# A change to a kernel

A Trainium2 kernel in raw Bass. Each change is traced through the code before it is run; then its result is given, and at the end why.

## The inputs

From the reference program:

~~~python
D_MODEL = 1024
BATCH = 1
SEQ = 512
DEPTH = 2
DEC_BATCH = 8
DEC_SEQ = 1
PAST_LEN = 4096
PAGE_SIZE = 128
N_EVEN = (DEPTH + 1) // 2
N_ODD = DEPTH // 2
GLA_HEADS = 4
GLA_DK = D_MODEL // 16
GLA_DV = D_MODEL // 8
GLA_RANK = 16
GLA_TAU = 16.0
RET_HEADS = 4
RET_DK = D_MODEL // 8
RET_DV = D_MODEL // 8
CHUNK = 64
CONV_W = 3
D_FF = D_MODEL * 11 // 4
ROPE_BASE = 10000.0
NORM_EPS = 1e-5
ALPHA = (2 * DEPTH) ** 0.25
BETA = (8 * DEPTH) ** -0.25
GLA_QK = GLA_HEADS * GLA_DK
GLA_V = GLA_HEADS * GLA_DV
RET_QK = RET_HEADS * RET_DK
RET_V = RET_HEADS * RET_DV
MIX_SPLITS = (GLA_QK, GLA_QK, GLA_V, GLA_RANK, GLA_V, RET_QK, RET_QK, RET_V, RET_V)
MIX_IN = sum(MIX_SPLITS)
MIX_V = GLA_V + RET_V
kernel_name = "gla_retnet_shortconv_convffn_deepnorm_step"
_drawn_inputs = setup_inputs
def setup_inputs(seed: int = 0) -> dict:
    key = jax.random.key(seed)
    ks = iter(jax.random.split(key, 32))
    def nrm(shape, scale):
        return jax.random.normal(next(ks), shape, jnp.float32) * scale
    return {
        "x_prompt": nrm((BATCH, SEQ, D_MODEL), 1.0),
        "x_sample": nrm((DEC_BATCH, DEC_SEQ, D_MODEL), 1.0),
        "state_gla": nrm((N_EVEN, DEC_BATCH, GLA_HEADS, GLA_DK, GLA_DV), 1.0),
        "state_ret": nrm((N_EVEN, DEC_BATCH, RET_HEADS, RET_DK, RET_DV), 1.0),
        "state_conv": nrm((N_ODD, DEC_BATCH, CONV_W - 1, D_MODEL), 1.0),
        "state_ffn": nrm((DEPTH, DEC_BATCH, CONV_W - 1, 2 * D_FF), 1.0),
        "w_mix_in": nrm((N_EVEN, D_MODEL, MIX_IN), D_MODEL ** -0.5),
        "w_gla_gate_up": nrm((N_EVEN, GLA_RANK, GLA_QK), GLA_RANK ** -0.5),
        "b_gla_gate": nrm((N_EVEN, GLA_QK), 0.01),
        "g_gla_norm": 1.0 + nrm((N_EVEN, GLA_DV), 0.01),
        "g_ret_norm": 1.0 + nrm((N_EVEN, RET_V), 0.01),
        "b_ret_norm": nrm((N_EVEN, RET_V), 0.01),
        "w_mix_out": nrm((N_EVEN, MIX_V, D_MODEL), BETA * MIX_V ** -0.5),
        "w_sc_in": nrm((N_ODD, D_MODEL, 3 * D_MODEL), D_MODEL ** -0.5),
        "w_sc_dw": nrm((N_ODD, CONV_W, D_MODEL), CONV_W ** -0.5),
        "b_sc_dw": nrm((N_ODD, D_MODEL), 0.01),
        "w_sc_out": nrm((N_ODD, D_MODEL, D_MODEL), BETA * D_MODEL ** -0.5),
        "ln1_g": 1.0 + nrm((DEPTH, D_MODEL), 0.01),
        "ln1_b": nrm((DEPTH, D_MODEL), 0.01),
        "w_ffn_in": nrm((DEPTH, D_MODEL, 2 * D_FF), D_MODEL ** -0.5),
        "w_ffn_dw": nrm((DEPTH, CONV_W, 2 * D_FF), CONV_W ** -0.5),
        "b_ffn_dw": nrm((DEPTH, 2 * D_FF), 0.01),
        "w_ffn_out": nrm((DEPTH, D_FF, D_MODEL), BETA * D_FF ** -0.5),
        "ln2_g": 1.0 + nrm((DEPTH, D_MODEL), 0.01),
        "ln2_b": nrm((DEPTH, D_MODEL), 0.01),
    }
def setup_inputs(seed=0):
    import zlib
    import numpy as np
    out = dict(_drawn_inputs(seed))
    spreads = {}
    factors = {'b_gla_gate': 8.0,
     'g_gla_norm': 26.389,
     'g_ret_norm': 28.154,
     'b_ret_norm': 29.071,
     'b_sc_dw': 48.714,
     'ln1_g': 3.63,
     'ln1_b': 3.747,
     'b_ffn_dw': 8.0,
     'ln2_g': 3.806,
     'ln2_b': 3.745}
    for name, (base, spread) in spreads.items():
        noise = np.random.default_rng([zlib.crc32(name.encode()), seed]).standard_normal(out[name].shape)
        drawn = base * np.exp(spread * noise) if base else spread * noise
        out[name] = __import__('jax').numpy.asarray(drawn.astype(out[name].dtype))
    for name, factor in factors.items():
        out[name] = (out[name] * factor).astype(out[name].dtype)
    return out
~~~

## The kernel

This version passes the check below. Parts that the changes do not touch are left out, as marked.

~~~python
from contextlib import ExitStack
import numpy as np
import concourse.bass as bass
from concourse import mybir
from concourse.alu_op_type import AluOpType as ALU
ACT = mybir.ActivationFunctionType
F32 = mybir.dt.float32
F32R = mybir.dt.float32r
U8 = mybir.dt.uint8
AX_X = mybir.AxisListType.X
P = 128
D = 1024
KD = D // P
T = 512
NS = 8
N = T + NS
HA = 256
FF = 2816
NF = FF // P
NU = 2 * NF
CW = 3
GH, GDK, DV, RH, RDK = 4, 64, 128, 4, 128
RANK = 16
C = 128
# ... lines 25 to 35 left out
NZ = sum(n for _, _, n in PARTS)
# ... lines 37 to 63 left out
def build(nc, x_prompt, x_sample, state_gla, state_ret, state_conv, state_ffn, w_mix_in, w_gla_gate_up,
# ... lines 65 to 69 left out
    base = nc.sbuf_base
    base += -base % 64
    room = nc.sbuf_usable_end - base - 64
    at = [base]
    def place(name, shape, dt, offset=None):
        n = int(np.prod(shape[1:])) * (1 if dt == U8 else 4)
        o = at[0] if offset is None else offset
        if offset is None:
            at[0] += n + -n % 64
        assert at[0] <= base + room and o + n <= base + room
        return nc.alloc_sbuf_tensor_at(name, shape, dt, offset=o)
    with ctx:
        slab = ctx.enter_context(nc.sbuf_tensor("slab", [P, room // 4], F32))
        B = 4 * N
        x32 = place("x32", [P, KD, N], F32)
        x_hi = place("x_hi", [P, KD, N], F32R)
        x_lo = place("x_lo", [P, KD, N], F32R)
        H = at[0]
        h_hi = place("h_hi", [P, NF, N], F32R, H)
        h_lo = place("h_lo", [P, NF, N], F32R, H + NF * B)
        at[0] = H + 2 * NF * B
        w_raw = place("w_raw", [P, 2, KD, 256], F32)
        w_hi = place("w_hi", [P, 2, KD, 256], F32R)
        w_lo = place("w_lo", [P, 2, KD, 256], F32R)
# ... lines 94 to 96 left out
        past_ffn = place("past_ffn", [P, DEPTH, NS, NU], F32)
        past_conv = place("past_conv", [P, NS, KD], F32)
        w_up = place("w_up", [RANK, 2 * P], F32, at[0])
        last_rows = place("last_rows", [P, NU, 2 + NS], F32)
# ... lines 101 to 128 left out
        s_rows0 = place("s_rows0", [NU, 2 * NS, P], F32, H + 34 * B + 2560)
        past_t = slot("past_t", 22, [P, NS, NU])
        a_lr = place("a_lr", [RANK, N], F32, H + 24 * B)
        mask_rows = slot("mask_rows", 40, [P, LEVELS + 1, P])
        shared = at[0]
        masks = place("masks", [P, LEVELS + 1, P], U8)
        decay = place("decay", [P, 2 * RH * C + RH], F32)
        samp = place("samp", [P, 2, NS, DV], F32)
        s_rows1 = place("s_rows1", [NU, 2 * NS, P], F32, at[0] - 8192)
        state = place("state", [P, 2, 4, DV], F32)
        state_g = place("state_g", [P, NC, 2, DV], F32, at[0] - 4096)
        tok_s = place("tok_s", [NS, 8, P], F32)
        v_blk = place("v_blk", [NS, NS, DV], F32)
        s_rows2 = place("s_rows2", [2 * NS, KD, P], F32, at[0] - 4096)
        e_last = place("e_last", [P, 2, NC], F32)
        a_samp = place("a_samp", [P, 2, NS], F32)
        inv = place("inv", [P, KD, 5], F32)
        end_att = at[0]
        at[0] = shared
        tmp = place("tmp", [P, 8, N], F32)
        row_out = place("row_out", [NU, 2 + NS, P], F32)
        ln_sum = place("ln_sum", [P, N], F32)
        ln_inv = place("ln_inv", [P, 2, 5], F32)
        ln_var = place("ln_var", [P, 3, 5], F32)
# ... lines 153 to 158 stand in the diff
            return ps_t[0:rows, b * 512 + lo:b * 512 + lo + n]
        def acc(slot):
            o = slot * 1024 + 256
            return ps_t[:, o:o + N]
        HALVES = [(0, HA), (HA, N)]
        def acc_half(slot, half):
            lo, hi = HALVES[half]
            o = slot * 1024 + 256
            return ps_t[:, o + lo:o + hi]
        made = {}
        def sem(name):
            if name not in made:
                made[name] = ctx.enter_context(nc.semaphore(name))
            return made[name]
        def bc(ap, dim, n):
            a = ap.unsqueeze(dim)
            return a.broadcast_to([*a.shape[:dim], n, *a.shape[dim + 1:]])
        def wsrc(w, k0, k, c0, c):
            return w[k0 * P:(k0 + k) * P, c0:c0 + c].rearrange("(k p) c -> p k c", p=P)
        units = [(w_mix_in[0], 0, KD, A_LR, P)]
        z_of = [None]
# ... lines 180 to 183 left out
        U_MIXOUT = len(units)
        units += [(w_mix_out[0], 0, KD, 256 * j, 256) for j in range(4)]
        U_IN, U_OUT = [0, 0], [0, 0]
        def ffn_units(l):
            U_IN[l] = len(units)
            for j in range(NF // 2):
                units.append((w_ffn_in[l], 0, KD, 256 * j, 256))
                units.append((w_ffn_in[l], 0, KD, FF + 256 * j, 256))
            U_OUT[l] = len(units)
            for j in range(4):
                for k0, k in K_GROUPS:
                    units.append((w_ffn_out[l], k0, k, 256 * j, 256))
        K_GROUPS = [(0, 8), (8, 8), (16, 6)]
        ffn_units(0)
        U_SCIN = len(units)
# ... lines 199 to 201 left out
        U_SCOUT = len(units)
        units += [(w_sc_out[0], 0, KD, 256 * j, 256) for j in range(4)]
        ffn_units(1)
        n_units = len(units)
# ... lines 206 to 208 left out
        Q_OUT = [Q_IN[0] + NU, 0]
# ... lines 210 to 212 left out
        Q_OUT[1] = Q_IN[1] + NU
        raw_loaded = [sem("raw_loaded0"), sem("raw_loaded1")]
        hi_made, lo_made = sem("hi_made"), sem("lo_made")
        tile0_done, unit_used, acc_free = sem("tile0_done"), sem("unit_used"), sem("acc_free")
        PR_MIXIN = 1
        PR_MIXOUT = PR_MIXIN + NZ // 2
        PR_IN = [PR_MIXOUT + 4, 0]
        PR_OUT = [PR_IN[0] + NF, 0]
        PR_SCIN = PR_OUT[0] + 4
        PR_SCOUT = PR_SCIN + 12
        PR_IN[1] = PR_SCOUT + 4
        PR_OUT[1] = PR_IN[1] + NF
        def load_unit(e, u):
            w, k0, k, c0, c = units[u]
            if u >= 2:
                e.wait_ge(lo_made, u - 1)
            e.dma_start(w_raw[:, u % 2, 0:k, 0:c],
                        w[k0 * P:(k0 + k) * P, c0:c0 + c].rearrange("(k p) c -> p k c", p=P)
                        ).then_inc(raw_loaded[u % 2], 16)
        def make_hi(e, u, par, loaded, k=KD, c=256):
            e.wait_ge(raw_loaded[par], loaded)
            if not (isinstance(u, int) and u < 2):
                e.wait_ge(unit_used, u - 1)
            e.activation(w_hi[:, par, 0:k, 0:c], w_raw[:, par, 0:k, 0:c], ACT.Copy).then_inc(hi_made, 1)
        def make_lo(e, u, par, k=KD, c=256):
            e.wait_ge(hi_made, u + 1)
            e.tensor_tensor(w_lo[:, par, 0:k, 0:c], w_raw[:, par, 0:k, 0:c],
                            w_hi[:, par, 0:k, 0:c].bitcast(F32), ALU.subtract).then_inc(lo_made, 1)
        def stage_hi(e, u):
            if u < n_units:
                make_hi(e, u, u % 2, 16 * (u // 2 + 1), units[u][2], units[u][4])
        def stage_lo(e, u):
            if u < n_units:
                make_lo(e, u, u % 2, units[u][2], units[u][4])
        def mm_tile(e, par, f, ks, xh, xl, first=True, last=True):
            for half, (lo, hi) in enumerate(HALVES):
                out = acc_half(f, half)
                for i, k in enumerate(ks):
                    wh = w_hi[:, par, i, f * P:(f + 1) * P]
                    wl = w_lo[:, par, i, f * P:(f + 1) * P]
                    e.matmul(out, wh, xh[:, k, lo:hi], start=(first and i == 0), stop=False)
                    e.matmul(out, wh, xl[:, k, lo:hi], start=False, stop=False)
                    mm = e.matmul(out, wl, xh[:, k, lo:hi], start=False, stop=(last and i == len(ks) - 1))
            return mm
        def mm_units(e, u, pr, n, par, xh, xl):
            for j in range(n):
                e.wait_ge(lo_made, u + j + 1)
                for f, done in enumerate((tile0_done, unit_used)):
                    e.wait_ge(acc_free, 2 * (pr + j) + f - 1)
                    mm_tile(e, (par + j) % 2, f, range(KD), xh, xl).then_inc(done, 1)
        def acc_wait(e, pr, u, f):
            if f == 0:
                e.wait_ge(tile0_done, pr)
            else:
                e.wait_ge(unit_used, u + 1)
        def vec(g, col, n=1):
            return vecs[:, g, col:col + n]
        def ffn_vec(l, j, tile):
            return vecs[:, 2 * l + j // 2, bass.ds((j % 2) * NU + tile, 1)]
# ... lines 272 to 276 left out
        def _(e):
# ... lines 278 to 286 left out
            for l in range(DEPTH):
                for j in range(4):
                    src = w_ffn_dw[l, j] if j < 3 else b_ffn_dw[l]
                    rows(2 * l + j // 2, (j % 2) * NU, src.rearrange("(t p) -> t p", p=P))
            for r, src in ((COL_LN1G, ln1_g), (COL_LN1B, ln1_b), (COL_LN2G, ln2_g), (COL_LN2B, ln2_b),
                           (COL_SCW, w_sc_dw[0]), (COL_SCB, b_sc_dw), (COL_BG, b_gla_gate),
                           (COL_GG, g_gla_norm), (COL_GR, g_ret_norm), (COL_BR, b_ret_norm)):
                rows(V_LN, r, src.rearrange("l (t p) -> (l t) p", p=P))
            for l, dst in ((0, s_rows0), (1, s_rows1)):
                e.dma_start(dst[:, :, :], state_ffn[l].rearrange("b j (t p) -> t (b j) p", p=P)
                            ).then_inc(sem("states_loaded"), 16)
            e.dma_start(s_rows2[:, :, :], state_conv[0].rearrange("b j (t p) -> (b j) t p", p=P)
                        ).then_inc(sem("states_loaded"), 16)
            e.dma_start(decay[:, :], c_decay).then_inc(sem("tables_loaded"), 16)
            e.dma_start(w_up[:, :], w_gla_gate_up[0]).then_inc(sem("tables_loaded"), 16)
            for l in range(DEPTH):
                e.dma_start(ffn_s[l, :, 0, :], state_ffn[l, :, 1, :]).then_inc(stored, 16)
            e.dma_start(conv_s[0, :, 0, :], state_conv[0, :, 1, :]).then_inc(stored, 16)
            n_stored[0] += 3
            e.wait_ge(sem("x_turned"), 8)
            e.dma_start(mask_rows[:, :, :], c_masks).then_inc(sem("tables_loaded"), 16)
            e.dma_start(rot[:, :, :], c_rotary).then_inc(sem("rot_loaded"), 16)
            def store_rows(n, tiles, p_dst, s_dst):
                e.wait_ge(sem("rows_out"), n)
                e.dma_start(p_dst.rearrange("n (t p) -> t n p", p=P), row_out[0:tiles, 0:2, :]
# ... lines 312 to 327 stand in the diff
                dst = y_prompt[0, j * P:(j + 1) * P, :] if j < 4 else y_sample[:, 0, :]
                e.dma_start(dst, y_tok[0:P if j < 4 else NS, j % 2, :]).then_inc(sem("y_stored%d" % (j % 2)), 16)
            e.wait_ge(stored, 16 * n_stored[0])
            e.wait_ge(sem("rows_stored"), 96)
            e.wait_ge(sem("y_stored0"), 48)
            e.wait_ge(sem("y_stored1"), 32)
        @block.tensor
        def _(e):
            e.wait_ge(sem("x_loaded"), 48)
            for f in range(KD):
                if f >= 4:
                    e.wait_ge(sem("x_copied"), f - 3)
                for j in range(5):
                    n = P if j < 4 else NS
                    o = (f % 4) * 1024 + 256 + j * P
                    tr = e.transpose(ps_t[:, o:o + n], x_tok[0:n, j, f * P:(f + 1) * P], ident[0:n, 0:n])
                tr.then_inc(sem("x_turned"), 1)
            e.wait_ge(sem("x_copied"), KD)
            e.wait_ge(sem("x_made"), KD)
            e.wait_ge(lo_made, 1)
            mm_tile(e, 0, 0, range(KD), x_hi, x_lo).then_inc(unit_used, 1)
            e.wait_ge(sem("vec_loaded"), 18 * 16)
            for g in range(5):
                n = 2 * NU if g < V_LN else N_V
# ... lines 352 to 357 left out
            for l, src in enumerate((s_rows0, s_rows1)):
                if l:
                    e.wait_ge(sem("past_made"), 2)
                for r in range(2 * NS):
                    tr = e.transpose(bank(5 + r // 8, P, (r % 8) * NU, NU), src[:, r, :], ident[0:NU, 0:NU])
                tr.then_inc(sem("past_turned"), 1)
            def unit_tile(u, f):
                if f == 0:
                    e.wait_ge(lo_made, u + 1)
                e.wait_ge(acc_free, 2 * u + f - 1)
                mm_tile(e, u % 2, f, range(KD), x_hi, x_lo).then_inc((tile0_done, unit_used)[f], 1)
# ... lines 369 to 373 left out
            for g in range(2):
                for half, (lo, hi) in enumerate(HALVES):
                    mm = e.matmul(acc_half(2 + g, half), w_up[:, g * P:(g + 1) * P], a_lr[:, lo:hi], start=True, stop=True)
            mm.then_inc(sem("gate_summed"), 1)
            unit_tile(2, 0)
            unit_tile(2, 1)
            def level(n):
# ... lines 381 to 386 left out
                for h in range(GH):
                    p = slice((h % 2) * GDK, (h % 2 + 1) * GDK)
                    for c in range(NC):
                        t = slice(c * C, (c + 1) * C)
                        k, q = (k_t, q_t) if n else (k_g, q_g)
                        mm = e.matmul(bank(4 + h, P, c * C, C), k[p, h // 2, t], q[p, h // 2, t], start=True, stop=True)
                mm.then_inc(sem("level_summed"), 1)
# ... lines 394 to 406 left out
            def gla_increments(cs):
                e.wait_ge(sem("gk_copied"), 1)
                for c in cs:
                    if c >= 2:
                        e.wait_ge(sem("gla_state"), c - 1)
                    for g in range(2):
                        mm = e.matmul(bank(6 + c % 2, P, g * 256, 256), k_tok[:, c, g * P:(g + 1) * P],
                                      v_tok[:, c, g * 256:(g + 1) * 256], start=True, stop=True)
                    mm.then_inc(sem("gla_inc"), 1)
            def gla_outputs():
                e.wait_ge(sem("gq_decayed"), 1)
                e.wait_ge(sem("gla_state"), NC)
                for h in range(GH):
                    p = slice((h % 2) * GDK, (h % 2 + 1) * GDK)
                    for c in range(NC):
                        t = slice(c * C, (c + 1) * C)
                        out = bank(4 + h, P, c * C, C)
                        mm = e.matmul(out, v_tok[:, c, h * DV:(h + 1) * DV], sc[:, h, t], start=True, stop=(c == 0))
                        if c:
                            mm = e.matmul(out, state_g[p, c - 1, h // 2, :], q_t[p, h // 2, t], start=False, stop=True)
                mm.then_inc(sem("gla_out"), 1)
            def ret_scores():
                e.wait_ge(sem("gla_copied"), 1)
                e.wait_ge(sem("rotated"), 2 * RH)
                for h in range(RH):
                    for c in range(NC):
                        t = slice(c * C, (c + 1) * C)
                        mm = e.matmul(bank(4 + h, P, c * C, C), k_r[:, h, t], q_r[:, h, t], start=True, stop=True)
                mm.then_inc(sem("rs_summed"), 1)
# ... lines 436 to 448 left out
            def ret_values():
                e.wait_ge(sem("gs_copied"), 1)
                e.wait_ge(acc_free, 2 * 11)
# ... lines 452 to 455 left out
            def ret_chunks(cs):
                e.wait_ge(sem("rv_copied"), 1)
                for c in cs:
# ... lines 459 to 461 left out
                    for h in range(RH):
                        mm = e.matmul(bank(6 + c % 2, P, h * DV, DV), k_tok[:, c, h * RDK:(h + 1) * RDK],
                                      v_tok[:, c, h * DV:(h + 1) * DV], start=True, stop=True)
                    mm.then_inc(sem("ret_inc"), 1)
# ... lines 466 to 469 left out
                    for h in range(RH):
                        out = bank(4 + c % 2, P, h * C, C)
                        mm = e.matmul(out, v_tok[:, c, h * DV:(h + 1) * DV], sc[:, h, t], start=True, stop=(c == 0))
                        if c:
                            mm = e.matmul(out, state[:, (c - 1) % 2, h, :], q_dec[:, h, t], start=False, stop=True)
                    mm.then_inc(sem("ret_out"), 1)
# ... lines 476 to 482 left out
            def outer(i):
# ... lines 484 to 487 left out
                for h in ((2 * i, 2 * i + 1) if i < 2 else (i + 2,)):
                    e.wait_ge(sem("v_blk_made"), h + 1)
                    for half in range(2):
                        rhs = v_blocks[h % 2][:, 4 * half:4 * half + 4, :]
                        if i < 2:
                            j = h % 2
                            mm = e.matmul(ps_t[j * GDK:(j + 1) * GDK, (b + half) * 512:(b + half + 1) * 512],
                                          tok_s[:, i, j * GDK:(j + 1) * GDK], rhs, start=True, stop=True)
                        else:
                            mm = e.matmul(bank(b + half), tok_r[:, i - 2, :], rhs, start=True, stop=True)
                    mm.then_inc(sem("outer_summed"), 1)
            def sample_out(i):
                b = 4 + 2 * (i % 2)
                e.wait_ge(sem("samp_made"), i + 1)
                if i < 2:
                    for j in range(2):
                        p = slice(j * GDK, (j + 1) * GDK)
                        for s in range(NS):
                            mm = e.matmul(bank(b + j, P, s, 1), samp[p, i, s, :], q_g[p, i, T + s:T + s + 1], start=True, stop=True)
                else:
                    for s in range(NS):
                        mm = e.matmul(bank(b, P, s, 1), samp[:, i % 2, s, :], q_r[:, i - 2, T + s:T + s + 1], start=True, stop=True)
                mm.then_inc(sem("samp_read"), 1)
# ... lines 511 to 517 left out
            for n, pieces in enumerate(between):
# ... lines 519 to 524 left out
            def token_sums(out, squares, start=True, stop=True):
                for j in range(5):
                    t0 = j * P if j < 4 else N - P
                    mm = e.matmul(out[:, j:j + 1], squares[:, t0:t0 + P], ones[:, 0:1], start=(start and j == 0), stop=stop,
                                  skip_group_check=True)
                return mm
            def spread(slot_, inv_):
                for j in range(5):
                    n = P if j < 4 else NS
                    o = slot_ * 1024 + 256 + j * P
                    mm = e.matmul(ps_t[:, o:o + n], inv_[:, j:j + 1].broadcast_to([P, P]), ident[:, P - n:P],
                                  start=True, stop=True)
                return mm
            e.wait_ge(acc_free, 2 * PR_MIXOUT)
            for grp in range(2):
                if grp:
                    e.wait_ge(sem("samp_out"), 2 + RH)
                for h in range(4 * grp, 4 * grp + 4):
                    if grp:
# ... lines 544 to 547 left out
                        for half, (lo, hi) in enumerate(HALVES):
                            mm = e.matmul(acc_half(0, half), ones[:, :], o_att[h][:, lo:hi], start=True, stop=True)
                        mm.then_inc(sem("hn_mean"), 1)
                    e.wait_ge(sem("hn_squared"), h + 1)
                    token_sums(bank(4, P, 8 * h, 5), sq[:, h % 2, :]).then_inc(sem("hn_var"), 1)
                e.wait_ge(sem("hn_inv"), grp + 1)
                for h in range(4 * grp, 4 * grp + 4):
                    if h >= 2:
                        e.wait_ge(sem("hn_scaled"), h - 1)
                    spread(h % 2, inv[:, h, :]).then_inc(sem("hn_spread"), 1)
            def ln_shift(n):
                e.wait_ge(sem("ln_summed"), n + 1)
                for half, (lo, hi) in enumerate(HALVES):
                    mm = e.matmul(acc_half(2, half), ones[:, :], ln_sum[:, lo:hi], start=True, stop=True)
                mm.then_inc(sem("ln_mean"), 1)
            def ln_sums(n):
                e.wait_ge(sem("ln_added"), (KD - 2) * (n + 1))
                token_sums(bank(7, P, 0, 5), ln_s1, True, False)
                token_sums(bank(6, P, 0, 5), ln_s2, True, False)
                e.wait_ge(sem("ln_centered"), KD * (n + 1))
                token_sums(bank(7, P, 0, 5), x32[:, KD - 1, :], False).then_inc(sem("ln_var"), 1)
                e.wait_ge(sem("ln_squared"), KD * (n + 1))
                token_sums(bank(6, P, 0, 5), ln_sq[:, (KD - 1) % 4, :], False).then_inc(sem("ln_var"), 1)
                e.wait_ge(sem("ln_inverse"), 2 * n + 1)
# ... lines 572 to 593 stand in the diff
                                    if n:
# ... lines 595 to 631 stand in the diff
                n = P if j < 4 else NS
                if j >= 2:
                    e.wait_ge(sem("y_out"), j - 1)
                for f in range(KD):
                    tr = e.transpose(bank(2 * (j % 2) + f // 4, n, (f % 4) * P, P), x32[:, f, j * P:j * P + n], ident[:, :])
                tr.then_inc(sem("y_turned"), 1)
        @block.gpsimd
        def _(e):
            def load_stage(i):
                if i < 2:
                    for j in range(2):
                        e.dma_start(samp[j * GDK:(j + 1) * GDK, i, :, :],
                                    state_gla[0, :, 2 * i + j].rearrange("b d v -> d b v")
                                    ).then_inc(sem("samp_loaded%d" % (i % 2)), 16)
                else:
                    for b in (slice(0, NS // 2), slice(NS // 2, NS)):
                        e.dma_start(samp[:, i % 2, b, :], state_ret[0, b, i - 2].rearrange("b d v -> d b v")
                                    ).then_inc(sem("samp_loaded%d" % (i % 2)), 16)
            def blocks(h):
                if h >= 2:
                    e.wait_ge(sem("outer_summed"), h - 1)
                v = tok_s[:, 4 + h, :] if h < GH else tok_r[:, h, :]
# ... lines 654 to 690 left out
            for n in range(2 * DEPTH):
# ... lines 692 to 700 left out
                for f in range(KD):
                    if n < 2 * DEPTH - 1:
                        e.wait_ge(sem("x_hi_made"), KD * (n + 1) + f + 1)
                        e.tensor_tensor(x_lo[:, f, :], x32[:, f, :], x_hi[:, f, :].bitcast(F32), ALU.subtract
                                        ).then_inc(sem("x_made"), 1)
        @block.scalar
        def _(e):
# ... lines 708 to 712 left out
            for f in range(KD):
                e.wait_ge(sem("x_copied"), f + 1)
                e.activation(x_hi[:, f, :], x32[:, f, :], ACT.Copy).then_inc(sem("x_hi_made"), 1)
            stage_hi(e, 0)
            stage_hi(e, 1)
            e.wait_ge(unit_used, 1)
            link(e.activation(a_lr[:, :], acc(0)[0:RANK, :], ACT.Copy))
            e.activation(a_samp[0:1, 0, 0:1], a_lr[0:1, 0:1], ACT.Copy).then_inc(acc_free, 1)
            e.activation(a_samp[0:1, 0, 1:2], a_lr[0:1, 0:1], ACT.Copy).then_inc(acc_free, 1)
            def tile_out(u, f):
                name, j = z_of[u]
                acc_wait(e, u, u, f)
                e.activation(zt[name][:, j + f, :], acc(f), ACT.Silu if name in ("r_g", "g_r") else ACT.Copy
                             ).then_inc(acc_free, 1)
# ... lines 727 to 742 left out
            def copy_blocks(n):
# ... lines 744 to 746 left out
                for s in range(0, C, 2 * h):
                    ins = e.activation(scores[s:s + h, :, s + h:s + 2 * h], sums[s:s + h, :, s + h:s + 2 * h], ACT.Copy)
# ... lines 749 to 753 left out
            def gla_values():
                e.wait_ge(sem("gv_turned"), 1)
                for c in range(NC):
                    ins = e.activation(v_tok[:, c, :], bank(4 + c), ACT.Copy)
                ins.then_inc(sem("gv_copied"), 1)
            def gla_keys():
                e.wait_ge(sem("gk_turned"), 1)
                for c in range(NC):
                    ins = e.activation(k_tok[:, c, 0:256], bank(4 + c // 2, P, (c % 2) * 256, 256), ACT.Copy)
                ins.then_inc(sem("gk_copied"), 1)
            def gla_outputs():
                e.wait_ge(sem("gla_out"), 1)
                for h in range(GH):
                    ins = e.activation(o_att[h][:, 0:T], bank(4 + h), ACT.Copy)
                ins.then_inc(sem("gla_copied"), 1)
            def gla_samples():
                e.wait_ge(sem("gs_turned"), 1)
                e.activation(tok_s[:, 0:2, :], bank(4, NS, 0, 256), ACT.Copy)
                e.activation(tok_s[:, 4:8, :], bank(5, NS), ACT.Copy).then_inc(sem("gs_copied"), 1)
            def ret_values():
                e.wait_ge(sem("rv_turned"), 1)
                for c in range(NC):
                    ins = e.activation(v_tok[:, c, :], bank(4 + c), ACT.Copy)
                ins.then_inc(sem("rv_copied"), 1)
            def ret_outputs(cs):
                for c in cs:
                    e.wait_ge(sem("ret_out"), c + 1)
                    e.activation(v_r[:, :, c * C:(c + 1) * C], bank(4 + c % 2).rearrange("p (h t) -> p h t", h=RH), ACT.Copy
                                 ).then_inc(sem("ret_copied"), 1)
            def ret_samples():
                e.wait_ge(sem("rs_turned"), 1)
                e.activation(tok_r[:, 0:4, :], bank(6, NS), ACT.Copy, scale=RDK ** -0.5)
                e.activation(tok_r[:, 4:8, :], bank(7, NS), ACT.Copy).then_inc(sem("rs_copied"), 1)
            def sample_out(i):
                b = 4 + 2 * (i % 2)
                e.wait_ge(sem("samp_read"), i + 1)
                for j in range(2 if i < 2 else 1):
                    ins = e.activation(o_att[2 * i + j if i < 2 else i + 2][:, T:N], bank(b + j, P, 0, NS), ACT.Copy)
# ... lines 792 to 798 left out
            for n, pieces in enumerate(after):
# ... lines 800 to 805 left out
                    decay_exp(0)
                if n == 16:
                    e.wait_ge(sem("gla_out"), 1)
                if n == 20:
                    e.wait_ge(sem("ret_out"), NC)
                tile_out(u, f)
                for piece in pieces:
                    piece()
            sample_out(4)
            sample_out(5)
            for grp in range(2):
                for h in range(4 * grp, 4 * grp + 4):
                    if grp:
                        e.wait_ge(sem("hn_centered"), h - GH + 1)
                    if h >= 2:
                        e.wait_ge(sem("hn_var"), h - 1)
                    e.activation(sq[:, h % 2, :], o_att[h], ACT.Square).then_inc(sem("hn_squared"), 1)
                e.wait_ge(sem("hn_var"), 4 * grp + 4)
                e.activation(inv[:, 4 * grp:4 * grp + 4, :],
                             bank(4, P, 32 * grp, 32).rearrange("p (h j) -> p h j", h=4)[:, :, 0:5],
                             ACT.Sqrt, bias=eps[:, :], scale=1.0 / DV).then_inc(sem("hn_root"), 1)
# ... lines 827 to 832 stand in the diff
                        e.wait_ge(sem(name), count)
                def squares(tiles):
                    for t in tiles:
                        e.wait_ge(sem("ln_centered"), KD * n + t + 1)
                        if t >= 5:
                            e.wait_ge(sem("ln_added"), (KD - 2) * n + t - 4)
                        elif t == 4:
                            e.wait_ge(sem("ln_added"), (KD - 2) * n + 1)
# ... lines 841 to 846 stand in the diff
                squares(range(5, KD))
                e.wait_ge(sem("ln_varied"), n + 1)
                e.activation(ln_inv[:, 0, :], ln_var[:, 2, :], ACT.Sqrt, bias=eps[:, :]).then_inc(sem("ln_root"), 1)
                for f in range(KD):
                    e.wait_ge(sem("ln_scaled"), KD * n + f + 1)
                    ins = e.activation(x32[:, f, :], x32[:, f, :], ACT.Identity, bias=vec(g, col_b + f), scale=vec(g, col_g + f))
                    if last:
                        ins.then_inc(sem("x_final"), 1)
# ... lines 855 to 868 stand in the diff
                with e.Fori(0, NF // 2) as i:
                    for s in range(2):
                        make_hi(e, u + 2 * i + s + 1, (u + s + 1) % 2, 16 * ((u + s + 1) // 2 + 1) + 16 * i)
                        if s == 0:
                            e.wait_ge(sem("mul_done"), NF * l + 2 * i + 1)
                        for f in range(2):
                            tile = NF * s + 2 * i + f
                            acc_wait(e, pr + 2 * i + s, u + 2 * i + s, f)
                            e.activation(tmp[:, 2 * s + f, :], acc(f), ACT.Identity,
                                         bias=ffn_vec(l, 3, tile), scale=ffn_vec(l, 2, tile))
                            e.activation(last_rows[:, bass.ds(tile, 1), :], acc(f)[:, T - 2:N].unsqueeze(1), ACT.Copy
                                         ).then_inc(sem("t_made"), 1)
                            if s == 0:
                                continue
                            e.wait_ge(acc_free, 2 * (pr + 2 * i + 1) + f + 1)
                            e.activation(tmp[:, 4 + f, :], tmp[:, 2 + f, :], ACT.Silu).then_inc(sem("silu_done"), 1)
# ... lines 885 to 891 stand in the diff
            for j in range(4):
                for part in range(3):
                    u, pr = U_SCIN + 3 * j + part, PR_SCIN + 3 * j + part
                    stage_hi(e, u + 1)
                    for f in range(2):
                        if part < 2:
                            if part == 0 and j:
                                e.wait_ge(sem("sc_gated"), 2 * j)
                            acc_wait(e, pr, u, f)
                            e.activation(tmp[:, 2 * part + f, :], acc(f), ACT.Copy).then_inc(acc_free, 1)
                        else:
                            e.wait_ge(acc_free, 2 * pr + f + 1)
                            e.activation(tmp[:, 6 + f, :], tmp[:, 4 + f, :], ACT.Identity,
                                         bias=vec(V_LN, COL_SCB + 2 * j + f), scale=vec(V_LN, COL_SCW + 2 * KD + 2 * j + f))
                            e.activation(last_rows[:, 2 * j + f, :], tmp[:, 4 + f, T - 2:N], ACT.Copy
                                         ).then_inc(sem("ch_rows"), 1)
# ... lines 908 to 914 stand in the diff
                n = P if j < 4 else NS
                e.wait_ge(sem("y_turned"), j + 1)
                if j >= 2:
                    e.wait_ge(sem("y_stored%d" % (j % 2)), 16 * (j // 2))
                e.activation(y_tok[0:n, j % 2, 0:512], bank(2 * (j % 2), n), ACT.Copy)
                e.activation(y_tok[0:n, j % 2, 512:D], bank(2 * (j % 2) + 1, n), ACT.Copy).then_inc(sem("y_out"), 1)
        @block.vector
        def _(e):
            step = [0]
            def link(ins):
                step[0] += 1
                ins.then_inc(sem("vec_step"), 1)
                e.wait_ge(sem("vec_step"), step[0])
            def split_x(f, n):
                e.wait_ge(sem("x_hi_made"), n)
                e.tensor_tensor(x_lo[:, f, :], x32[:, f, :], x_hi[:, f, :].bitcast(F32), ALU.subtract
                                ).then_inc(sem("x_made"), 1)
            e.memset(ones[:, :], 1.0)
            link(e.memset(eps[:, :], EPS))
            for f in range(KD):
                e.wait_ge(sem("x_turned"), f + 1)
# ... lines 936 to 943 left out
            for g in range(5):
                n = 2 * NU if g < V_LN else N_V
# ... lines 946 to 958 left out
            for l in range(DEPTH):
                e.wait_ge(sem("past_turned"), l + 2)
                for half in range(2):
                    b = slice(4 * half, 4 * half + 4)
                    rows = bank(5 + half, P, 0, 8 * NU).rearrange("p (b j t) -> p b j t", b=4, j=2)
                    for j, out in ((0, past_ffn[:, l, b, :]), (1, scratch[:, b, :])):
                        w = vecs[:, 2 * l, j * NU:(j + 1) * NU]
# ... lines 966 to 1041 left out
            def rotate(x, tiles, u):
                e.wait_ge(sem("rot_loaded"), 16)
                for h in tiles:
                    e.wait_ge(acc_free, 2 * (u + h // 2) + h % 2 + 1)
# ... lines 1046 to 1108 left out
            for n, pieces in enumerate(steps):
                if n % 2 == 0:
                    stage_lo(e, 4 + n // 2)
                if n == 0:
                    e.wait_ge(acc_free, 2 * 3)
# ... lines 1114 to 1121 left out
            for grp in range(2):
# ... lines 1123 to 1139 left out
                for h in range(4 * grp, 4 * grp + 4):
                    e.wait_ge(sem("h_hi_made"), h + 1)
                    e.tensor_tensor(h_lo[:, h, :], o_att[h], h_hi[:, h, :].bitcast(F32), ALU.subtract
                                    ).then_inc(sem("h_made"), 1)
            def residual(n, u, pr, per):
                for j in range(4):
                    for g in range(per):
                        stage_lo(e, u + per * j + g + 1)
                    for f in range(2):
                        t = 2 * j + f
                        acc_wait(e, pr + j, u + per * j + per - 1, f)
                        if t > KD // 2:
                            e.tensor_tensor(x32[:, t, :], x32[:, t, :], acc(f), ALU.add).then_inc(sem("ln_centered"), 1)
                            e.wait_ge(sem("ln_centered"), KD * n + t + 1)
                            e.memset(ones_one[:, :], 1.0).then_inc(acc_free, 1)
                            continue
                        e.scalar_tensor_tensor(x32[:, t, :], x32[:, t, :], ALPHA, acc(f), ALU.mult, ALU.add
                                               ).then_inc(acc_free, 1)
                        e.wait_ge(acc_free, 2 * (pr + j) + f + 1)
# ... lines 1159 to 1188 left out
            def ffn(l):
                u, pr = U_IN[l], PR_IN[l]
                with e.Fori(0, NF // 2) as i:
                    for s in range(2):
                        make_lo(e, u + 2 * i + s + 1, (u + s + 1) % 2)
                        for f in range(2):
                            tile = NF * s + 2 * i + f
                            n = NU * l + 4 * i + 2 * s + f
                            t = tmp[:, 2 * s + f, :]
                            e.wait_ge(sem("t_made"), n + 1)
# ... lines 1199 to 1202 left out
                            e.scalar_tensor_tensor(t[:, 2:T], acc(f)[:, 0:T - 2], ffn_vec(l, 0, tile), t[:, 2:T],
                                                   ALU.mult, ALU.add).then_inc(acc_free, 1)
                            if s == 0:
                                continue
                            e.wait_ge(sem("silu_done"), NF * l + 2 * i + f + 1)
                            e.tensor_tensor(tmp[:, 6 + f, :], tmp[:, 4 + f, :], tmp[:, f, :], ALU.mult).then_inc(sem("mul_done"), 1)
                            e.wait_ge(sem("h_hi_made"), KD * (l + 1) + NF * l + 2 * i + f + 1)
                            e.tensor_tensor(h_lo[:, bass.ds(2 * i + f, 1), :], tmp[:, 6 + f:7 + f, :],
                                            h_hi[:, bass.ds(2 * i + f, 1), :].bitcast(F32), ALU.subtract).then_inc(sem("h_made"), 1)
                residual(2 * l + 1, U_OUT[l], PR_OUT[l], 3)
# ... lines 1213 to 1215 left out
            residual(0, U_MIXOUT, PR_MIXOUT, 1)
# ... lines 1217 to 1219 left out
            for j in range(4):
                for part in range(3):
                    u, pr = U_SCIN + 3 * j + part, PR_SCIN + 3 * j + part
                    stage_lo(e, u + 1)
                    if part == 2:
                        for f in range(2):
                            acc_wait(e, pr, u, f)
                            e.wait_ge(acc_free, 2 * pr)
                            if j:
                                e.wait_ge(sem("h_hi_made"), KD + NF + 2 * j)
                            e.tensor_tensor(tmp[:, 4 + f, :], acc(f), tmp[:, 2 + f, :], ALU.mult).then_inc(acc_free, 1)
                for f in range(2):
                    t = 2 * j + f
                    y, ch = tmp[:, 6 + f, :], tmp[:, 4 + f, :]
                    e.wait_ge(sem("ch_rows"), t + 1)
# ... lines 1235 to 1238 left out
                for f in range(2):
                    t = 2 * j + f
                    e.wait_ge(sem("h_hi_made"), KD + NF + t + 1)
                    e.tensor_tensor(h_lo[:, t, :], tmp[:, 6 + f, :], h_hi[:, t, :].bitcast(F32), ALU.subtract
                                    ).then_inc(sem("h_made"), 1)
            residual(2, U_SCOUT, PR_SCOUT, 1)
# ... lines 1245 to 1267 left out
~~~

## The check

Each version is built for the chip and then run in the instruction-level simulator with its race detector on. The run must end, and the outputs must be finite and agree with the reference within bounds. A version can fail by a data race, a semaphore race, a deadlock, NaN or inf, wrong values, a read of memory that it has not written, or a refusal by the build. The simulator fills memory that was never written with NaN and refuses most reads of bytes that still belong to an earlier tile.

## Change 1, to the kernel above

~~~diff
--- before.py
+++ after.py
@@ -153,6 +153,7 @@
         ln_sq, ln_s1, ln_s2 = tmp[:, 0:4, :], tmp[:, 4, :], tmp[:, 5, :]
         y_tok = place("y_tok", [P, 2, D], F32, H)
         at[0] = max(at[0], end_att)
+        print("FREE", base + room - at[0], end_att-at[0])
         ps_t = ctx.enter_context(nc.psum_tensor("ps", [P, 8 * 512], F32))
         ps = ps_t[:, :]
         def bank(b, rows=P, lo=0, n=512):
@@ -312,16 +313,16 @@
                             ).then_inc(sem("rows_stored"), 16)
                 e.dma_start(s_dst.rearrange("b (t p) -> t b p", p=P), row_out[0:tiles, 2:2 + NS, :]
                             ).then_inc(sem("rows_stored"), 16)
-            for u in range(2, U_OUT[0] + 3):
+            for u in range(2, U_OUT[0] + 8):
                 load_unit(e, u)
             store_rows(1, NU, ffn_p[0, 0], ffn_s[0, :, 1, :])
-            for u in range(U_OUT[0] + 3, U_SCOUT + 3):
+            for u in range(U_OUT[0] + 8, U_SCOUT + 4):
                 load_unit(e, u)
             store_rows(2, KD, conv_p[0, 0], conv_s[0, :, 1, :])
-            for u in range(U_SCOUT + 3, U_OUT[1] + 3):
+            for u in range(U_SCOUT + 4, U_OUT[1] + 8):
                 load_unit(e, u)
             store_rows(3, NU, ffn_p[1, 0], ffn_s[1, :, 1, :])
-            for u in range(U_OUT[1] + 3, n_units):
+            for u in range(U_OUT[1] + 8, n_units):
                 load_unit(e, u)
             for j in range(5):
                 e.wait_ge(sem("y_out"), j + 1)
@@ -572,22 +573,44 @@
                 spread(3, ln_inv[:, 0, :]).then_inc(sem("ln_spread"), 1)
                 e.wait_ge(sem("ln_inverse"), 2 * n + 2)
                 spread(2, ln_inv[:, 1, :]).then_inc(sem("ln_spread"), 1)
-            def turn_rows(n, tiles, ready):
-                e.wait_ge(*ready)
+            def turn_rows(n):
+                tiles = KD if n == 2 else NU
+                e.wait_ge(*((sem("ch_rows"), KD) if n == 2 else (sem("t_made"), NU * (n // 2 + 1))))
                 for r in range(2 + NS):
                     tr = e.transpose(bank(4 + r // 4, tiles, (r % 4) * P, P), last_rows[:, 0:tiles, r], ident[:, :])
                 tr.then_inc(sem("rows_turned"), 1)
-            def project_out(pr, u, kgroups, n, xh, xl):
+            def first_unit(u, pr, made, count, xh, xl):
+                e.wait_ge(lo_made, u + 1)
+                e.wait_ge(acc_free, 2 * pr)
+                for k in range(KD):
+                    e.wait_ge(made, count + k + 1)
+                    for f, done in enumerate((tile0_done, unit_used)):
+                        for half, (lo, hi) in enumerate(HALVES):
+                            wh, wl = (w[:, u % 2, k, f * P:(f + 1) * P] for w in (w_hi, w_lo))
+                            e.matmul(acc_half(f, half), wh, xh[:, k, lo:hi], start=(k == 0), stop=False)
+                            e.matmul(acc_half(f, half), wh, xl[:, k, lo:hi], start=False, stop=False)
+                            mm = e.matmul(acc_half(f, half), wl, xh[:, k, lo:hi], start=False, stop=(k == KD - 1))
+                        if k == KD - 1:
+                            mm.then_inc(done, 1)
+            def project_out(pr, u, kgroups, n, xh, xl, count):
                 per = len(kgroups)
-                for j in range(4):
+                if n == 0:
+                    e.wait_ge(sem("h_made"), KD)
+                if per == 1:
+                    first_unit(u, pr, sem("h_made"), count, xh, xl)
+                for j in range(per == 1, 4):
                     for g, (k0, k) in enumerate(kgroups):
                         e.wait_ge(lo_made, u + per * j + g + 1)
+                        if j == 0:
+                            e.wait_ge(sem("h_made"), count + k0 + k)
                         for f in range(2):
                             if g == 0:
                                 e.wait_ge(acc_free, 2 * (pr + j) + f - 1)
                             mm = mm_tile(e, (u + per * j + g) % 2, f, range(k0, k0 + k), xh, xl, g == 0, g == per - 1)
                             if f == 1:
                                 mm.then_inc(unit_used, 1)
+                                if j == 1 and g == 0 and n:
+                                    turn_rows(n)
                             elif g == per - 1:
                                 mm.then_inc(tile0_done, 1)
                                 if j == 2:
@@ -595,37 +618,19 @@
                                         e.wait_ge(sem("rows_out"), n)
                                     ln_shift(n)
                 ln_sums(n)
-            def first_unit(u, pr, n):
-                e.wait_ge(lo_made, u + 1)
-                e.wait_ge(acc_free, 2 * pr)
-                for k in range(KD):
-                    e.wait_ge(sem("x_made"), KD * (n + 1) + k + 1)
-                    for f, done in enumerate((tile0_done, unit_used)):
-                        for half, (lo, hi) in enumerate(HALVES):
-                            wh, wl = (w[:, u % 2, k, f * P:(f + 1) * P] for w in (w_hi, w_lo))
-                            e.matmul(acc_half(f, half), wh, x_hi[:, k, lo:hi], start=(k == 0), stop=False)
-                            e.matmul(acc_half(f, half), wh, x_lo[:, k, lo:hi], start=False, stop=False)
-                            mm = e.matmul(acc_half(f, half), wl, x_hi[:, k, lo:hi], start=False, stop=(k == KD - 1))
-                        if k == KD - 1:
-                            mm.then_inc(done, 1)
             def ffn(l):
-                first_unit(U_IN[l], PR_IN[l], 2 * l)
+                first_unit(U_IN[l], PR_IN[l], sem("x_made"), KD * (2 * l + 1), x_hi, x_lo)
                 mm_units(e, U_IN[l] + 1, PR_IN[l] + 1, 1, U_IN[l] + 1, x_hi, x_lo)
                 with e.Fori(0, NF // 2 - 1) as i:
                     mm_units(e, U_IN[l] + 2 + 2 * i, PR_IN[l] + 2 + 2 * i, 2, U_IN[l], x_hi, x_lo)
-                turn_rows(2 * l, NU, (sem("t_made"), NU * (l + 1)))
-                e.wait_ge(sem("h_made"), KD + NF * (l + 1) + KD * l)
-                project_out(PR_OUT[l], U_OUT[l], K_GROUPS, 2 * l + 1, h_hi, h_lo)
-            e.wait_ge(sem("h_made"), KD)
-            project_out(PR_MIXOUT, U_MIXOUT, [(0, KD)], 0, h_hi, h_lo)
+                project_out(PR_OUT[l], U_OUT[l], K_GROUPS, 2 * l + 1, h_hi, h_lo, KD + (NF + KD) * l)
+            project_out(PR_MIXOUT, U_MIXOUT, [(0, KD)], 0, h_hi, h_lo, 0)
             ffn(0)
-            first_unit(U_SCIN, PR_SCIN, 1)
+            first_unit(U_SCIN, PR_SCIN, sem("x_made"), KD * 2, x_hi, x_lo)
             mm_units(e, U_SCIN + 1, PR_SCIN + 1, 1, U_SCIN + 1, x_hi, x_lo)
             with e.Fori(0, 5) as i:
                 mm_units(e, U_SCIN + 2 + 2 * i, PR_SCIN + 2 + 2 * i, 2, U_SCIN, x_hi, x_lo)
-            turn_rows(1, KD, (sem("ch_rows"), KD))
-            e.wait_ge(sem("h_made"), KD + NF + KD)
-            project_out(PR_SCOUT, U_SCOUT, [(0, KD)], 2, h_hi, h_lo)
+            project_out(PR_SCOUT, U_SCOUT, [(0, KD)], 2, h_hi, h_lo, KD + NF)
             ffn(1)
             e.wait_ge(sem("x_final"), KD)
             for j in range(5):
@@ -827,6 +832,14 @@
                 for h in range(4 * grp, 4 * grp + 4):
                     e.wait_ge(sem("hn_done"), h + 1)
                     e.activation(h_hi[:, h, :], o_att[h], ACT.Copy).then_inc(sem("h_hi_made"), 1)
+            def rows_back(n, tiles):
+                e.wait_ge(sem("rows_turned"), n + 1)
+                if n:
+                    e.wait_ge(sem("rows_stored"), 32 * n)
+                for r in range(0, 2 + NS, 4):
+                    k = min(4, 2 + NS - r)
+                    ins = e.activation(row_out[0:tiles, r:r + k, :], bank(4 + r // 4, tiles, 0, k * P), ACT.Copy)
+                ins.then_inc(sem("rows_out"), 1)
             def norm(n, u, per, g, col_g, col_b, last=False):
                 if n == 0:
                     for name, count in (("samp_stored0", 96), ("samp_stored1", 96), ("gla_p_stored", 32), ("ret_p_stored", 16)):
@@ -841,6 +854,8 @@
                         e.activation(ln_sq[:, t % 4, :], x32[:, t, :], ACT.Square).then_inc(sem("ln_squared"), 1)
                 for j in range(3 * per):
                     stage_hi(e, u + j + 1)
+                    if n and j == 2 * per - 1:
+                        rows_back(n - 1, KD if n == 2 else NU)
                 squares(range(5))
                 for j in range(3 * per, 4 * per):
                     stage_hi(e, u + j + 1)
@@ -855,14 +870,6 @@
                         continue
                     link(ins)
                     e.activation(x_hi[:, f, :], x32[:, f, :], ACT.Copy).then_inc(sem("x_hi_made"), 1)
-            def rows_back(n, tiles):
-                e.wait_ge(sem("rows_turned"), n + 1)
-                if n:
-                    e.wait_ge(sem("rows_stored"), 32 * n)
-                for r in range(0, 2 + NS, 4):
-                    k = min(4, 2 + NS - r)
-                    ins = e.activation(row_out[0:tiles, r:r + k, :], bank(4 + r // 4, tiles, 0, k * P), ACT.Copy)
-                ins.then_inc(sem("rows_out"), 1)
             def ffn(l):
                 u, pr = U_IN[l], PR_IN[l]
                 e.activation(eps_copy[:, :], eps[:, :], ACT.Silu)
@@ -885,7 +892,6 @@
                             e.wait_ge(sem("mul_done"), NF * l + 2 * i + f + 2)
                             e.activation(h_hi[:, bass.ds(2 * i + f, 1), :], tmp[:, 6 + f:7 + f, :], ACT.Copy
                                          ).then_inc(sem("h_hi_made"), 1)
-                rows_back(2 * l, NU)
                 norm(2 * l + 1, U_OUT[l], 3, V_LN, COL_LN2G + KD * l, COL_LN2B + KD * l, last=(l == 1))
             norm(0, U_MIXOUT, 1, V_LN, COL_LN1G, COL_LN1B)
             ffn(0)
@@ -908,7 +914,6 @@
                 for f in range(2):
                     e.wait_ge(sem("sc_gated"), 2 * j + f + 1)
                     e.activation(h_hi[:, 2 * j + f, :], tmp[:, 6 + f, :], ACT.Copy).then_inc(sem("h_hi_made"), 1)
-            rows_back(1, KD)
             norm(2, U_SCOUT, 1, V_LN, COL_LN1G + KD, COL_LN1B + KD)
             ffn(1)
             for j in range(5):
~~~

### Trace

1. Hunks in order.
 - A `print` after the `at[0]` maximum. No bytes move.
 - Sync queue: the three splits of the load loops move from +3 to +8 (`U_OUT`) and +4 (`U_SCOUT`). Touches `w_raw`, `raw_loaded`, `rows_stored`.
 - Tensor queue: `turn_rows(n)` derives its tile count and wait. `first_unit` takes a semaphore and count. `project_out` gains `count`, starts single-group projections with `first_unit`, waits `h_made` per K group and calls `turn_rows` after unit j=1, g=0. Touches PSUM slots 0 and 1, banks 4 to 6, `h_hi`, `h_lo`, `last_rows`.
 - Scalar queue: `rows_back` moves from before `norm` to inside it, at `j == 2 * per - 1`. Touches banks 4 to 6, `row_out`, `rows_out`.

2. Load coverage. The ranges are 2..U_OUT[0]+7, +8..U_SCOUT+3, U_SCOUT+4..U_OUT[1]+7, then to `n_units` = U_OUT[1]+12. No unit is skipped or doubled. Each load still waits `lo_made >= u - 1`, so the raw slot's previous reader has finished, and `make_lo` itself waits on `hi_made`.

3. Does the sync queue starve the scalar queue around `store_rows(1)`? Let u = U_OUT[0], per = 3. `rows_back(0)` comes at j=5, after `stage_hi(e, u+6)`. That needs the load of u+6, which precedes the store. The last load before the store is u+7; it waits `lo_made >= u+6`, meaning unit u+5 has been split. Vector does `stage_lo` of u+4, u+5, u+6 at residual j=1, and scalar stages hi for u+5 at j=4. So the queue reaches the store, and load u+8 only waits for `rows_out` 1. Closed.

4. The tensor side of that meeting. `rows_back(0)` waits `rows_turned >= 1`. Tensor turns rows after unit u+3, f=1, which needs `acc_free >= 2(pr+1)`, given by vector's residual j=0, and `lo_made >= u+4`, given at the end of that j's staging. `stage_hi(u+6)` needs `unit_used >= u+5`, meaning units through u+4 are used; tensor runs u+4 straight after `turn_rows`. At j=2, g=2, f=0 it waits `rows_out >= n` before `ln_shift`. Units u+6, u+7, u+8 must be staged first: hi of u+6 precedes `rows_back`, and u+7 and u+8 follow it. `rows_back` depends on nothing past u+4 apart from that hi, so there is no cycle.

5. The same for n=2, per = 1, u = U_SCOUT. Scalar: `stage_hi(u+1)`, `stage_hi(u+2)` (needs `unit_used >= u+1`, from `first_unit`), `rows_back(1, KD)`, `stage_hi(u+3)`. Tensor: `first_unit` on u, unit u+1, `turn_rows(2)`, unit u+2 f=0, wait `rows_out` 2, `ln_shift`. Unit u+1 f=1 needs `acc_free >= 2(pr+1)`, from vector j=0. Vector j=1 needs `stage_lo(u+2)`, whose hi precedes `rows_back`. Load u+3 precedes `store_rows(2)`. `rows_back(1)` also waits `rows_stored >= 32`, the two DMAs of `store_rows(1)`, issued long before. For n=3 the numbers are step 4's, with `rows_stored >= 64`. No cycle.

6. Waits belonging to the removed blocks. `turn_rows` waits: n=1 gives `t_made >= 44`, n=2 `ch_rows >= 8`, n=3 `t_made >= 88`. The old calls with arguments 0, 1, 2 gave the same values. `rows_back(n - 1, ...)` gives 0, 1, 2 with tiles 44, 8, 44. The wait for all of `h_made` before `project_out` is replaced by step 7's waits.

7. `h_made` counts. Increments: 8 in head norm, 22 in `ffn(0)`, 8 in the short convolution, 22 in `ffn(1)`. `count` is 0, 8, 30, 38. `KD + (NF + KD) * l` gives 8 and 38; `KD + NF` gives 30. Group waits at j=0 are count+8, +16, +22, and j=1..3 inherit them. Each `h_made` follows vector's read of that `h_hi` tile, after `h_hi_made`, so both halves of the tile are written. Tensor reading tiles 0 to 7 while scalar and vector write tiles 20 and 21 meets disjoint bytes.

8. Does starting before all of h is done let tensor overwrite a PSUM slot still being read? Three-group case: f=0 waits `acc_free >= 2 * pr - 1`, f=1 `2 * pr`. The last ffn unit releases f=0 then f=1, each through the `scalar_tensor_tensor` on vector, which follows `t_made`, incremented after both scalar reads of `acc(f)`. `first_unit` waits 2·pr outright. Vector's part-2 multiply is the only printed reader of the last short-convolution slots and carries the increment. The n=0 case is sharper, since `spread(h % 2, ...)` uses slots 0 and 1 outside `acc_free`; `e.wait_ge(sem("h_made"), KD)` under `if n == 0` keeps the old ordering there.

9. `first_unit` itself: halves of slot 0 occupy columns 256..511 and 512..775, banks 0 and 1; slot 1 takes banks 2 and 3. Four open groups, four banks, so no `start` clears another group; the Trainium skill's PSUM page puts that hazard within one bank and quadrant. `tile0_done` and `unit_used` each rise once at k=7, as the skipped j=0 did. `range(True, 4)` yields 1, 2, 3.

10. Banks 4 to 6 while projecting. Writers: transposes, then `ln_shift` (slot 2, banks 4 and 5), then `ln_sums` (banks 7 and 6, and through its `spread` calls slots 3 and 2). Scalar's copies come between, fenced by `rows_turned` and `rows_out`. The projection itself uses banks 0 to 3. The previous norm's `spread` data in slots 2 and 3 was consumed before x was rebuilt, which the ffn's first unit waits for through `x_made`.

11. `last_rows` is now read later. Its next printed writer is scalar in the following short convolution or ffn, after `rows_back` on the same queue waited `rows_turned`. `row_out` is rewritten only after `rows_stored`. `rows_back` is defined ahead of `norm`, and `first_unit` ahead of `project_out`.

12. Left out: lines 1159 to 1188, which begin inside `residual`, and 1199 to 1202. The printed waits place scalar's square work after `ln_shift`, and the move does not put `rows_back` ahead of any hi that vector needs at j=0 or 1.

13. Weighing: no fault was met. The riskiest new access is tensor's early entry into slots 0 and 1 before h is finished, closed by the `acc_free` waits of step 8 and, for n=0, by the retained `h_made` wait. The riskiest wait is `rows_back` inside the staging loop, and steps 3 to 5 find no cycle. The forecast is a pass.

Verdict before the run: it passes the check (chance of passing: 88 in 100).

### Result

The version passed the check.

## Why change 1 passed

A near version deadlocked:

~~~text
DeadlockException: Deadlock detected!
simulate(): machine quiescent with 9 timeline(s) still parked — deadlock:
  Core 0: ACT waits for SP, SP waits for ACT.
  The program has branches, so an instruction said to be still to come may never run.
  Core 0: ACT is stuck at I-7646 (EventSemaphore, just before kernel.py:237): raw_loaded0 (Sem100) is 352 and must be >= 368. SP I-240 (DMACopy, kernel.py:230) would add 16, but comes 2 instructions after I-237, where SP is stuck; 29 more instructions would add to it.
[cut]
~~~

From that version to this one:

~~~diff
--- before.py
+++ after.py
@@ -314,14 +314,14 @@
                 e.dma_start(s_dst.rearrange("b (t p) -> t b p", p=P), row_out[0:tiles, 2:2 + NS, :]
                             ).then_inc(sem("rows_stored"), 16)
-            for u in range(2, U_OUT[0] + 3):
+            for u in range(2, U_OUT[0] + 8):
                 load_unit(e, u)
             store_rows(1, NU, ffn_p[0, 0], ffn_s[0, :, 1, :])
-            for u in range(U_OUT[0] + 3, U_SCOUT + 3):
+            for u in range(U_OUT[0] + 8, U_SCOUT + 4):
                 load_unit(e, u)
             store_rows(2, KD, conv_p[0, 0], conv_s[0, :, 1, :])
-            for u in range(U_SCOUT + 3, U_OUT[1] + 3):
+            for u in range(U_SCOUT + 4, U_OUT[1] + 8):
                 load_unit(e, u)
             store_rows(3, NU, ffn_p[1, 0], ffn_s[1, :, 1, :])
-            for u in range(U_OUT[1] + 3, n_units):
+            for u in range(U_OUT[1] + 8, n_units):
                 load_unit(e, u)
             for j in range(5):
~~~

The easiest place to break is the sync queue around `store_rows(1, ...)`, which waits `rows_out` 1. That increment comes from `rows_back`, now called inside `norm` under `if n and j == 2 * per - 1`. For `per` = 3 this is j = 5, after `stage_hi` has asked for units u+1 to u+6 with u = `U_OUT[0]`. Their loads must therefore be issued before the store. `range(2, U_OUT[0] + 8)` issues loads through u+7.

The near version stopped at `U_OUT[0] + 3`, so through u+2. In its message ACT waits for `raw_loaded0` 368 and has 352. Since 368 = 16 · 23, an even unit with u // 2 + 1 = 23 is wanted: unit 44. The 29 later increments are units 46 to 102, which makes 103 units unless a further odd one exists. On that count `U_OUT[0]` is 41 and unit 44 is u+3, the first load behind the store. SP is likely parked in `store_rows(1, ...)`; the cut message does not print its wait.

Before the change, `rows_back(2 * l, NU)` ran before `norm`, so +3 was enough. The deciding rule comes from the code: a queue issues in order, and a store must not precede a load that its own `rows_out` needs.

On a chip. No chip run of this version is shown, and a pass in the simulator leaves that open.

The trace in hindsight. The forecast was right. Step 3 decided it: it listed u+6 as needed before `rows_back(0)` and placed its load ahead of the store, which the near version's deadlock confirms. One statement there is false: "load u+8 only waits for `rows_out` 1". The store waits for that; load u+8 also waits `lo_made >= u+7`, meaning unit u+6 is split, and its hi precedes `rows_back`, so the conclusion stands. Steps 4 and 5 close the tensor side, and the passing run agrees with them. Step 12 rested partly on left-out lines of `residual`.

To carry over. When a producer moves later in a staging loop, list the units that loop needs before it, and check that the load queue issues them all before the store that waits on that producer.
